# A change to a kernel

A Trainium2 kernel in raw Bass. Each change is traced through the code before it is run; then its result is given, and at the end why.

## The inputs

From the reference program:

~~~python
D_MODEL = 1024
BATCH = 1
SEQ = 512
DEPTH = 2
N_A_LAYERS = DEPTH // 2
N_B_LAYERS = DEPTH - N_A_LAYERS
CONV_WIDTH = 3
D_FF = 2816
N_HEADS = 8
QK_NOPE_DIM = 128
QK_ROPE_DIM = 64
V_HEAD_DIM = 128
Q_LORA_RANK = 512
KV_LORA_RANK = 256
ROPE_THETA = 10000.0
RMS_EPS = 1e-6
Q_BLOCK = 128
DEPTH_2 = 1
HEAD_DIM = 64
A_GROUPS = 4
A_WIDTH = A_GROUPS * HEAD_DIM
CHUNK = 128
B_HEADS = 6
B_WIDTH = B_HEADS * HEAD_DIM
DIL_PAIRS = ((128, 1), (512, 4), (2048, 16))
C_HEADS_PER_GROUP = 2
C_GROUPS = len(DIL_PAIRS)
C_HEADS = C_GROUPS * C_HEADS_PER_GROUP
C_WIDTH = C_HEADS * HEAD_DIM
C_DILATIONS = tuple(d for (w, d) in DIL_PAIRS for _ in range(C_HEADS_PER_GROUP))
N_OFFSETS = DIL_PAIRS[0][0] // DIL_PAIRS[0][1] + 1
MIX_WIDTH = A_WIDTH + B_WIDTH + C_WIDTH
IN_WIDTH = 2 * A_WIDTH + 3 * B_WIDTH + 3 * C_WIDTH
EPS = 1e-6
N_MOD = 6
_drawn_inputs = setup_inputs
def setup_inputs(seed=0):
    out = dict(first_inputs(seed))
    for name, value in second_inputs(seed + 1).items():
        if name != "x":
            out[name + "_2"] = value
    return out
def setup_inputs(seed=0):
    import zlib
    import numpy as np
    out = dict(_drawn_inputs(seed))
    spreads = {}
    factors = {'b_mix_norm': 8.0,
     'b_q_norm': 8.0,
     'kv_in_norm': 8.0,
     'kv_norm': 8.0,
     'ffn_norm': 2.939,
     'g_sgu_2': 5.374,
     'conv_b_2': 4.281,
     'b_sp_2': 2.811}
    for name, (base, spread) in spreads.items():
        noise = np.random.default_rng([zlib.crc32(name.encode()), seed]).standard_normal(out[name].shape)
        drawn = base * np.exp(spread * noise) if base else spread * noise
        out[name] = __import__('jax').numpy.asarray(drawn.astype(out[name].dtype))
    for name, factor in factors.items():
        out[name] = (out[name] * factor).astype(out[name].dtype)
    return out
~~~

## The kernel

This version passes the check below. Parts that the changes do not touch are left out, as marked.

~~~python
from contextlib import ExitStack
import numpy as np
import concourse.bass as bass
from concourse import mybir
F32 = mybir.dt.float32
F32R = mybir.dt.float32r
I32 = mybir.dt.int32
BF16 = mybir.dt.bfloat16
ACT = mybir.ActivationFunctionType
ALU = mybir.AluOpType
AX_X = mybir.AxisListType.X
P = 128
D = 1024
KD = D // P
S = 512
# ... lines 16 to 24 left out
HD = 64
A_W, B_W, C_W = 256, 384, 384
# ... lines 27 to 32 left out
TILE = BLK * P
RAW = 4
SPL = 2
ADA = 3
CONV = 3
LINE = 4 * S
def vec_layout():
    at, out = 0, {}
    for name, n in (("a_mix", KD), ("a_conv", CONV * KD), ("b_mix", KD), ("q_norm", KQ), ("kv_in", KD),
# ... lines 42 to 47 left out
    out["width"] = at
    return out
def const_layout():
# ... lines 51 to 55 left out
    out["width"] = at
    return out
PHASES = (
    ("A_CH", 16, [1]), ("A_B", 8, [1]), ("A_OUT", 8, [1]),
    ("UP0", 2 * FF, [1]), ("DN0", 24, [0, 0, 1]),
    ("DKV", 3, [1]), ("DQ", 4, [1]), ("UKV", 4, [4]), ("UQ", 6, [2]), ("WO", 8, [1]),
    ("UP1", 2 * FF, [1]), ("DN1", 24, [0, 0, 1]),
    ("IN2", 8, [0, 0, 0, 4]), ("IN2R", 2, [1]), ("IN2F", 12, [1]), ("OUT2", 8, [1]), ("UP2", 2 * FF, [1]), ("DN2", 24, [0, 0, 1]),
)
def schedule():
    t0, m0, done_t, done_m, steps = {}, {}, [], [], 0
    for name, tiles, ends in PHASES:
        t0[name], m0[name] = len(done_t), len(done_m)
        for i in range(tiles):
            n = ends[i % len(ends)]
            for _ in range(n):
                steps += 1
                done_m.append(steps)
            steps += n == 0
# ... lines 75 to 81 stand in the diff
    return own
def build(nc, w_tiles, ada_tiles, c_in, x_in, vec_in, const_in, rope_in, mask_in, gsgu_in, wsp_in, pos_in, out):
    T0, M0, DONE_T, DONE_M = schedule()
    NT = len(DONE_T)
    BY_DVE = halves(T0)
    V = vec_layout()
    C = const_layout()
    ctx = ExitStack()
    with ctx:
        def sb(name, shape, dt=F32, stack=ctx, align=32):
            return stack.enter_context(nc.sbuf_tensor(name, shape, dt, align_bytes=align))
        def sem(name):
            return ctx.enter_context(nc.semaphore(name))
        vec = sb("vec", [P, -(-V["width"] // 16) * 16])
        cst = sb("cst", [P, C["width"]])
# ... lines 97 to 100 left out
        gsgu = sb("gsgu", [P, A_W])
        nt = sb("nt", [P, 8, 4])
        X = sb("X", [P, KD, S], align=LINE)
        XH = sb("XH", [P, KD, S], F32R, align=LINE)
        XL = sb("XL", [P, KD, S], F32R, align=LINE)
        raw = sb("raw", [P, RAW, TILE])
        WH = [sb(f"WH{i}", [P, TILE], F32R, align=LINE) for i in range(SPL)]
        WL = [sb(f"WL{i}", [P, TILE], F32R, align=LINE) for i in range(SPL)]
# ... lines 109 to 111 left out
        rbl = sb("rbl", [P, S])
# ... lines 113 to 172 left out
        vst = sb("vst", [P, 3, 4 * GROUPS], F32, st2)
        posi = sb("posi", [P, S], I32, st2)
        st2.close()
        st2 = ExitStack()
        ZB = [sb(f"ZB{i}", [P, 2, S], F32, st2) for i in range(6)]
        EB = [sb(f"EB{i}", [P, 2, S], F32, st2) for i in range(5)]
        st2.close()
        st2 = ExitStack()
        PC += [sb(f"PC{i}", [P, S + 2 * P], F32, st2) for i in (2, 3)]
        PCT = [sb(f"PCT{i}", [P, S + 2 * P], F32, st2) for i in range(4)]
        st2.close()
        st.close()
        MB = (AT[:, 0, :], SQ[:, 0, :], AT[:, 1, :], SQ[:, 1, :])
        PB = [SQ[:, 0, :], SQ[:, 1, :], RA[:, :], RB[:, :]]
        SB = (4, 5, 2, 3)
# ... lines 188 to 197 stand in the diff
        s_ada_in = [sem(f"s_ada_in{i}") for i in range(ADA)]
        s_ada = sem("s_ada")
        s_cact = sem("s_cact")
        s_set = sem("s_set")
        s_sq = sem("s_sq")
        s_acc = sem("s_acc")
        s_sq2 = sem("s_sq2")
        s_acc2 = sem("s_acc2")
        s_early = sem("s_early")
        s_ms = sem("s_ms")
        s_ssum = sem("s_ssum")
        s_root = sem("s_root")
        s_rb = sem("s_rb")
        s_dg = sem("s_dg")
        s_bc = sem("s_bc")
        s_xh = sem("s_xh")
        s_xl = sem("s_xl")
# ... lines 215 to 273 left out
        def vcol(name, i):
            first = V[name][0]
            return vec[:, first + i:first + i + 1] if isinstance(i, int) else vec[:, bass.ds(i + first, 1)]
        def cc(name):
            return cst[:, C[name][0]:C[name][0] + C[name][1]]
        def at(t, i):
            return t[:, i, :] if isinstance(i, int) else t[:, bass.ds(i, 1), :].rearrange("p a b -> p (a b)")
        def f32(ap):
            return ap.bitcast(F32)
        def low_done(t):
            mine = t in BY_DVE
            return (s_lov if mine else s_lo), sum((u in BY_DVE) == mine for u in range(t + 1))
        NORM_CHUNKS = [KD, KD, KD, KKV, KQ, KD, KD, KD, KD]
        N_A, N_F0, N_KV, N_LK, N_LQ, N_F1, N_FIN, N_F2, N_END = range(9)
        SQ0 = [sum(NORM_CHUNKS[:i]) for i in range(10)]
        APART = (N_FIN, N_F2, N_END)
        ACC0 = [sum(NORM_CHUNKS[:i]) - sum(n < i for n in APART) for i in range(10)]
        E_A, E_F0, E_KV, E_Q, E_F1, E_M2, E_F2 = range(7)
        XL0 = [KD * e for e in range(E_M2 + 1)] + [KD * E_M2 + KD // 2]
        RB_AT = {n: i for i, n in enumerate((N_A, N_F0, N_KV, N_LK, N_F1))}
        XLP0 = {E_M2: 0, E_F2: KD // 2}
        NB_KV, NB_Q, NB_M2, NB_F2 = 0, KKV, KKV + KQ, KKV + KQ + KD
        N_TOK = 2 * (A_W // P) + C_W // P + B_W // P
# ... lines 297 to 302 stand in the diff
            return bank[:, :].rearrange("p (g q) -> p g q", g=2)
        def block_a(a):
            return a // 8 * 2 + a % 2, a % 8 // 2
        STEPS_B = [(c, kb) for c in range(B_HEADS // 2) for kb in (3, 2, 1, 0)]
        BLOCKS_B = len(STEPS_B)
        KEYS_AT = N_TOK + 2 * (B_W // P)
        BESIDE = {KEYS_AT + 2 * i: i for i in range(3)}
        BANK_Z, BANK_R, BANK_B = (4, 5), (6, 7), (1, 0, 2)
        def both(banks, a, b):
            return PS[:, banks[0] * S:(banks[1] + 1) * S].rearrange("p (c s) -> p c s", s=S)[:, :, a:b]
        BANKS_Z, BANKS_T, BANK_C = (0, 3), 5, (7, 2)
        def two_banks(first):
            return PS[:, first * S:first * S + S + 2 * P]
        PAIR_END = [4 * c + 3 for c in range(B_HEADS // 2)]
        class Chain:
            def __init__(self, eng, s):
# ... lines 319 to 344 left out
            if chain:
                chain.n += times * per
        @block.sync
        def _(sp):
            def load(t):
                slot = t % RAW
                if t >= RAW:
                    sp.wait_ge(*low_done(t - RAW))
                sp.dma_start(raw[:, slot, :], w_tiles[t]).then_inc(s_raw[slot], 16)
            def load_ada(n, m):
                if m == 0:
                    sp.wait_ge(s_hl, FF * (n + 1))
                else:
                    sp.wait_ge(s_ada, ADA * (KD * n + m))
                for q in range(ADA):
# ... lines 360 to 369 stand in the diff
                    load_crow()
                if t == T0["UP1"] + RAW:
                    sp.wait_ge(s_ol, HEADS)
                    load_crow()
                for n in range(2):
                    down = t - T0[f"DN{n}"]
                    if down == 5:
                        load_ada(n, 0)
                    elif down >= 6 and down % 3 == 0 and down <= 3 * KD:
                        load_ada(n, down // 3 - 1)
                if t == T0["DN0"] + 3 * KD + 2:
                    sp.wait_ge(s_ada, ADA * KD)
                    for half in range(2):
                        sp.dma_start(trig[:, half, :], rope_in[half]).then_inc(s_in["rope"], 16)
            for m in range(KD):
                sp.wait_ge(s_fin, m + 1)
                sp.dma_start(out[:, m, :], X[:, m, :]).then_inc(s_out, 16)
            sp.wait_ge(s_out, 16 * KD)
        @block.gpsimd
        def _(pool):
            def lo(t, k):
                if isinstance(t, int) and t in BY_DVE:
                    return
                pool.wait_ge(s_hi, t + 1)
                nc.gpsimd.tensor_tensor(WL[k % SPL][:, :], raw[:, k, :], f32(WH[k % SPL][:, :]),
                                        ALU.subtract).then_inc(s_lo, 1)
            def modulated(e):
                for k in range(1, KD, 2):
                    pool.wait_ge(s_xh, KD * e + k + 1)
                    nc.gpsimd.tensor_tensor(XL[:, k, :], MB[k % 4], f32(XH[:, k, :]), ALU.subtract)\
                        .then_inc(s_xlp, 1)
            def lo_tiles(first, end):
                start = -(-first // RAW) * RAW
                for t in range(first, min(start, end)):
                    lo(t, t % RAW)
                def four(i):
                    for k in range(RAW):
                        lo(i * RAW + (start + k), k)
                rounds = max(0, (end - start) // RAW)
                repeat(pool, rounds, four, peel=rounds)
                for t in range(start + rounds * RAW, end):
                    lo(t, t % RAW)
            lo_tiles(0, T0["IN2"] + SPL)
            modulated(E_M2)
            pool.wait_ge(s_in["wsp"], 16)
            nc.gpsimd.affine_select(out=WS[:, :, :], in_=WS[:, :, :], compare_op=ALU.is_ge, fill=0.0, base=0,
                                    pattern=[[0, GROUPS], [1, P]], channel_multiplier=-1).then_inc(s_ws, 1)
            lo_tiles(T0["IN2"] + SPL, T0["UP2"] + SPL)
            modulated(E_F2)
            lo_tiles(T0["UP2"] + SPL, NT)
# ... lines 420 to 430 stand in the diff
                nc.scalar.activation(WH[t % SPL][:, :], raw[:, slot, :], ACT.Copy).then_inc(s_hi, 1)
            def ahead(t, i=0, per=0):
                if not isinstance(i, int) or t + i * per + SPL < NT:
                    act.wait_ge(s_pe, i * per + DONE_T[t])
                    hi(t + SPL, i, per)
            def apart():
                act.wait_ge(s_set, 1)
            def square(n, m, k, src):
                act.wait_ge(s_acc, m + (ACC0[n] - 1))
                nc.scalar.activation(SQ[:, k % 2, :], src, ACT.Square).then_inc(s_sq, 1)
            def token_root(n, dim=D):
                if n in APART:
                    act.wait_ge(s_ms, 1 + APART.index(n))
                else:
                    act.wait_ge(s_ssum, n + 1)
# ... lines 446 to 451 left out
            def residual(phase, tiles_per_m, gname, n, second=False):
                per = 4 * tiles_per_m
                def body(i):
                    for k in range(4):
# ... lines 456 to 462 left out
                        if gname:
                            nc.scalar.activation(at(XH, m), at(X, m), ACT.Copy, scale=vcol(gname, m))\
                                .then_inc(s_xh, 1)
                        nc.scalar.activation(SQ[:, k % 2, :], at(X, m), ACT.Square).then_inc(s_sq, 1)
                        if second:
                            act.wait_ge(s_acc2, m + 1)
                            apart()
                            nc.scalar.activation(AT[:, k % 2, :], at(X, m), ACT.Square, scale=vcol("final", m))\
# ... lines 471 to 474 left out
            def up(f, phase, bias):
# ... lines 476 to 485 left out
                def body(i):
# ... lines 487 to 489 left out
                            hidden_hi(jj - 1)
                        ahead(t, i, 4)
                        newest_tap(M, i, CG, TG, jj)
                        act.wait_ge(s_gc, jj + (FF * f + 1))
                        apart()
                        nc.scalar.activation(CG[:, :], CG[:, :], ACT.Silu, bias=vcol("conv_b", jj) if bias else 0.0)\
                            .then_inc(s_sg, 1)
                        ahead(t + 1, i, 4)
                        if j or not isinstance(i, int):
                            act.wait_ge(s_hl, jj + FF * f)
                        newest_tap(M + 1, i, CU, TU, jj + FF)
                    if isinstance(i, int) and f < 2:
                        act.wait_ge(s_in["c"], 16 * (f + 1))
                        nc.scalar.activation(crow, crow, ACT.Silu).then_inc(s_cact, 1)
                nc.scalar.preload_act_table(ACT.Silu)
# ... lines 505 to 524 stand in the diff
                        root(N_A, D, rb)
                    if not isinstance(i, int) or k > 0:
                        ahead(T0["A_CH"] + k, i, 4)
            repeat(act, 4, a_ch, peel=1)
            def a_b(i):
                for k in range(4):
                    ahead(T0["A_B"] + k, i, 4)
                    act.wait_ge(s_y, i * 4 + (k + 1))
                    apart()
                    nc.scalar.activation(at(MH, i * 4 + k), CU[:, :], ACT.Copy).then_inc(s_yh, 1)
            repeat(act, 2, a_b)
            residual("A_OUT", 1, "ffn_norm0", N_F0)
            root(N_F0, D, rb)
            up(0, "UP0", False)
            residual("DN0", 3, "kv_in", N_KV)
            ahead(T0["DKV"])
            root(N_KV, D, rb)
            for m in range(KD):
                nc.scalar.activation(QXH[:, m, :], X[:, m, :], ACT.Copy, scale=vcol("b_mix", m)).then_inc(s_xh, 1)
# ... lines 544 to 549 left out
            root(N_LK, KV_LORA, rbl)
# ... lines 551 to 563 left out
            for k in range(2, 4):
                if k == 2:
                    for m in range(KQ):
                        act.wait_ge(s_nb, NB_Q + m + 1)
                        nc.scalar.activation(XH[:, m, :], QL[:, m, :], ACT.Copy, scale=vcol("q_norm", m))\
# ... lines 569 to 575 left out
            def block_exp(a):
                L = (block_a(a)[1] + 1) * P
# ... lines 578 to 583 left out
            def block_norm(b):
                L = (block_a(b)[1] + 1) * P
# ... lines 586 to 603 left out
            act.dma_start(MK[:, :], mask_in.bitcast(BF16)).then_inc(s_in["mask"], 16)
            act.dma_start(WS[:, :, :], wsp_in).then_inc(s_in["wsp"], 16)
            act.dma_start(posi[:, :], pos_in).then_inc(s_in["pos"], 16)
            act.wait_ge(s_ms, 1)
            nc.scalar.activation(nt[:, 2:4, :], nt[:, 0:2, :], ACT.Sqrt, scale=1.0 / D).then_inc(s_root, 1)
            def modulated(nb0, shift):
                for m in range(KD):
                    act.wait_ge(s_nb, nb0 + m + 1)
                    b = mod[:, shift * KD + m:shift * KD + m + 1]
                    if m % 2 == 0:
                        nc.scalar.activation(XH[:, m, :], MB[m % 4], ACT.Identity, bias=b).then_inc(s_xh, 1)
                    else:
                        ch.link(nc.scalar.activation(MB[m % 4], MB[m % 4], ACT.Identity, bias=b))
                        nc.scalar.activation(XH[:, m, :], MB[m % 4], ACT.Copy).then_inc(s_xh, 1)
# ... lines 618 to 622 left out
            def pair_hi(c):
                act.wait_ge(s_bo, PAIR_END[c] + 1)
                nc.scalar.activation(XH[:, 2 + c, :], ps[BANK_B[c]][:, :], ACT.Copy).then_inc(s_y2h, 1)
# ... lines 626 to 660 left out
            def class_hi(r):
                act.wait_ge(s_co, 2 * r + 2)
                nc.scalar.activation(XH[:, 5:8, r::4],
# ... lines 664 to 675 left out
            for b in range(len(BESIDE), BLOCKS_B + 3):
                stick(b)
                if b == 5:
                    for c in range(A_W // P):
                        act.wait_ge(s_aux, AUX_YA + c + 1)
                        nc.scalar.activation(XH[:, c, :], ps[2 + c][:, :], ACT.Copy).then_inc(s_y2h, 1)
# ... lines 682 to 702 left out
        def _(dve):
# ... lines 704 to 722 left out
            def product(M, i=0, per=0):
                dve.wait_ge(s_pe, i * per + DONE_M[M])
# ... lines 725 to 742 left out
            def residual(phase, tiles_per_m, e, gname, n, gate=None, modulation=None, second=False, then=None):
                per = 4 * tiles_per_m
                def body(i):
                    for k in range(4):
# ... lines 747 to 751 left out
                        if gate is None:
                            ins = v.tensor_tensor(at(X, m), bank, at(X, m), ALU.add)
                        else:
                            g = gm[:, gate, m:m + 1] if isinstance(m, int) else \
                                gm[:, gate, :][:, bass.ds(m, 1)]
                            ins = v.scalar_tensor_tensor(at(X, m), bank, g, at(X, m), ALU.mult, ALU.add)
                        ins.then_inc(s_ev, 1)
                        if gname:
                            lo_half(at(XH, m), at(XL, m), at(X, m), vcol(gname, m), (s_xh, m + (KD * e + 1)), s_xl)
                        if n in APART and m == KD - 1:
                            early_sums(n)
                            if then is not None:
                                low(then, 0)
                            continue
                        add_square(n, m, k)
                        if second:
                            dve.wait_ge(s_sq2, m + 1)
                            dve.wait_ge(s_acc2, m + 2)
                            v.tensor_tensor(rbl[:, :], rbl[:, :], AT[:, k % 2, :], ALU.add).then_inc(s_acc2, 1)
# ... lines 771 to 775 left out
            def low(t, i):
                dve.wait_ge(s_hi, i * 4 + (t + 1))
                v.tensor_tensor(WL[t % SPL][:, :], raw[:, t % RAW, :], f32(WH[t % SPL][:, :]),
                                ALU.subtract).then_inc(s_lov, 1)
            def up(f, phase, deferred):
# ... lines 781 to 797 left out
                def body(i):
                    for j in range(2):
                        t, M, jj = T0[phase] + 2 * j, M0[phase] + 2 * j, i * 2 + j
                        taps = i * 4 + (2 * FF * f + 2 * j)
                        evict(M, i, TG)
                        if j or not isinstance(i, int):
                            hidden_lo(jj - 1)
                        low(t + SPL, i)
                        older_taps(CG, TG, jj, taps + 1, lambda ins: ins.then_inc(s_gc, 1))
                        evict(M + 1, i, TU)
                        low(t + 1 + SPL, i)
                        older_taps(CU, TU, jj + FF, taps + 2, ch.link)
                        dve.wait_ge(s_sg, jj + (FF * f + 1))
                        if deferred:
                            ins = v.tensor_tensor(CU[:, :], CU[:, :], CG[:, :], ALU.mult)
                        else:
                            ins = v.scalar_tensor_tensor(CU[:, :], CU[:, :], vcol("conv_b", jj + FF), CG[:, :],
                                                         ALU.add, ALU.mult)
# ... lines 816 to 825 stand in the diff
            def a_ch(i):
                for k in range(2):
                    for half, dst in enumerate((CG, CU)):
                        M = M0["A_CH"] + 2 * k + half
                        product(M, i, 4)
                        v.tensor_tensor(dst[:, :], ps[M % 4][:, :], rb[:, :], ALU.mult).then_inc(s_ev, 1)
                    dve.wait_ge(s_ev, i * 4 + (M + 1))
                    ch.link(v.tensor_tensor(TG[:, 2:S + 2], CG[:, :], CU[:, :], ALU.mult))
                    conv(at(CV, i * 2 + k), TG, "a_conv", i * 2 + k, KD, ch.link)
            repeat(dve, 4, a_ch, ch, 8)
            def a_b(i):
                for k in range(4):
                    j, M = i * 4 + k, M0["A_B"] + k
                    product(M, i, 4)
                    v.tensor_tensor(CG[:, :], ps[M % 4][:, :], rb[:, :], ALU.mult).then_inc(s_ev, 1)
# ... lines 841 to 879 left out
            def rope(M, dst, scale=1.0):
# ... lines 881 to 885 left out
            for m in range(KD):
                lo_half(QXH[:, m, :], QXL[:, m, :], X[:, m, :], vcol("b_mix", m), (s_xh, KD * E_Q + m + 1), s_xl)
# ... lines 888 to 897 left out
            v.reciprocal(rbl[:, :], rbl[:, :]).then_inc(s_rb, 1)
            dve.wait_ge(s_rb, RB_AT[N_LK] + 1)
            for m in range(KKV):
                v.tensor_tensor(CL[:, m, :], CL[:, m, :], rbl[:, :], ALU.mult).then_inc(s_nb, 1)
# ... lines 902 to 914 left out
            def key_rope(j):
# ... lines 916 to 920 left out
                elif j == 2:
# ... lines 922 to 925 left out
            for t in range(HEADS // 2):
# ... lines 927 to 942 left out
                if t == 2:
                    for m in range(KQ):
                        lo_half(XH[:, m, :], XL[:, m, :], QL[:, m, :], vcol("q_norm", m), (s_lh, KKV + m + 1), s_ll)
            dve.wait_ge(s_in["rope"], 32)
            for p in range(HEADS // 2):
                rope(M0["UQ"] + p, QR[:, p, :])
# ... lines 949 to 954 left out
            dve.wait_ge(s_in["const"], 16)
# ... lines 956 to 962 left out
            def block_max(a):
                L = (block_a(a)[1] + 1) * P
# ... lines 965 to 971 left out
            def block_copy(b):
                L = (block_a(b)[1] + 1) * P
# ... lines 974 to 997 left out
            for half in range(2):
                v.memset(rbl[:, half * (S // 2):(half + 1) * (S // 2)], 0.0).then_inc(s_acc2, 1)
# ... lines 1000 to 1002 left out
            b0 = V["b_ada"][0]
            ch.link(v.tensor_tensor(mod[:, :], mod[:, :], vec[:, b0:b0 + 6 * KD], ALU.add))
            for row, (part, g) in enumerate(((1, "g_mix"), (4, "g_ffn"))):
                ch.step(v.scalar_tensor_tensor(gm[:, row, :], mod[:, part * KD:(part + 1) * KD], 1.0,
                                               vec[:, V[g][0]:V[g][0] + KD], ALU.add, ALU.mult))
            for row, part in ((2, 2), (3, 5)):
                ch.link(v.tensor_scalar(gm[:, row, :], mod[:, part * KD:(part + 1) * KD], 1.0, None, ALU.add))
            ch.link(v.tensor_tensor(gm[:, 0, :], gm[:, 0, :], vec[:, V["final"][0]:V["final"][0] + KD], ALU.mult))
# ... lines 1011 to 1018 left out
            def modulated(e, nb0, row, shift, r):
                for m in range(KD + 1):
                    if m < KD:
                        if m >= 4 and m % 2 == 0:
                            dve.wait_ge(s_xl, XL0[e] + m // 2 - 1)
                        elif m >= 4:
                            dve.wait_ge(s_xlp, XLP0[e] + m // 2 - 1)
                        v.scalar_tensor_tensor(MB[m % 4], X[:, m, :], gm[:, row, m:m + 1], r[:, :],
                                               ALU.mult, ALU.mult).then_inc(s_nb, 1)
                    k = m - 1
                    if k >= 0 and k % 2 == 0:
                        dve.wait_ge(s_xh, KD * e + k + 1)
                        v.scalar_tensor_tensor(XL[:, k, :], MB[k % 4],
                                               mod[:, shift * KD + k:shift * KD + k + 1], f32(XH[:, k, :]),
                                               ALU.add, ALU.subtract).then_inc(s_xl, 1)
            modulated(E_M2, NB_M2, 0, 0, ps[4])
            dve.wait_ge(s_bc, 3)
            def first_result(m):
                ch.step(v.scalar_tensor_tensor(X[:, m, :], X[:, m, :], vcol("final", m), ps[7][:, :],
# ... lines 1038 to 1044 left out
            def positions():
                dve.wait_ge(s_in["pos"], 16)
                ch.link(v.tensor_copy(rbl[:, :], posi[:, :]))
                ch.link(v.tensor_scalar(rbl[:, :], rbl[:, :], vcol("inv_freq", 0), None, ALU.mult))
            def angle(dst, quarter):
                ch.link(v.tensor_scalar(acc[:, :], rbl[:, :], 1.0 / two_pi, quarter, ALU.mult, ALU.add))
                ch.link(v.tensor_scalar(acc[:, :], acc[:, :], magic, None, ALU.add))
                ch.link(v.tensor_scalar(acc[:, :], acc[:, :], -magic, None, ALU.add))
                ch.link(v.scalar_tensor_tensor(dst[:, :], acc[:, :], -part1, rbl[:, :], ALU.mult, ALU.add))
# ... lines 1054 to 1057 left out
            def in_tile(k):
# ... lines 1059 to 1064 left out
                elif k in (8, 9):
                    to_aux(k - 8, M0["IN2R"] + k - 8)
                elif k < N_TOK:
                    pass
                elif k < KEYS_AT:
# ... lines 1070 to 1072 left out
                else:
                    if k == KEYS_AT:
                        dve.wait_ge(s_trig, 2)
                    rope(M, FT[:, k - KEYS_AT, :], scale=QK_SCALE if k < KEYS_AT + 3 else 1.0)
# ... lines 1077 to 1082 left out
            def v_norm():
# ... lines 1084 to 1087 left out
                dve.wait_ge(s_in["gsgu"], 16)
                v.tensor_tensor(VN[:, :, :], VN[:, :, :], gsgu[:, :].unsqueeze(1).to_broadcast([P, 4, A_W]),
# ... lines 1090 to 1116 left out
            def pair_lo(c):
                dve.wait_ge(s_y2h, 2 + c + 1)
                v.tensor_tensor(XL[:, 2 + c, :], ps[BANK_B[c]][:, :], f32(XH[:, 2 + c, :]), ALU.subtract)\
# ... lines 1120 to 1151 left out
            def class_lo(r):
                dve.wait_ge(s_y2h, 5 + r + 1)
                v.tensor_tensor(XL[:, 5:8, r::4], ps[BANK_C[r % 2]][:, 0:3 * P].rearrange("p (c q) -> p c q", c=3),
                                f32(XH[:, 5:8, r::4]), ALU.subtract).then_inc(s_y2l, 1)
# ... lines 1156 to 1168 left out
            for b in range(len(BESIDE), BLOCKS_B + 3):
# ... lines 1170 to 1172 left out
                if b == 6:
                    for c in range(A_W // P):
                        dve.wait_ge(s_y2h, c + 1)
                        v.tensor_tensor(XL[:, c, :], ps[2 + c][:, :], f32(XH[:, c, :]), ALU.subtract)\
# ... lines 1177 to 1207 left out
            for m in range(KD):
                v.scalar_tensor_tensor(X[:, m, :], X[:, m, :], vcol("g_final", m), ps[4][:, :], ALU.mult, ALU.mult)\
                    .then_inc(s_fin, 1)
        @block.tensor
        def _(pe):
            mm = nc.tensor.matmul
            def tile_ready(t, i=0, per=0):
                s, n = low_done(t)
                pe.wait_ge(s, i * per + n)
            def bank_free(M, i=0, per=0):
                if M >= 4:
                    pe.wait_ge(s_ev, i * per + (M - 3))
                elif not isinstance(i, int) or i > 0:
                    pe.wait_ge(s_ev, i * per + (M - 3))
            def dot(bank, t, blk, xh, xl, first, last):
                h = WH[t % SPL][:, blk * P:(blk + 1) * P]
                lo = WL[t % SPL][:, blk * P:(blk + 1) * P]
                mm(bank, h, xh, start=first, stop=False)
                mm(bank, h, xl, start=False, stop=False)
                return mm(bank, lo, xh, start=False, stop=last)
            def wide(t, M, i=0, per=0, before=None, src=(XH, XL), ready=True, within=None):
                if ready:
                    tile_ready(t, i, per)
                bank_free(M, i, per)
                for k in range(KD):
                    if before:
                        before(k)
                    last = dot(ps[M % 4][:, :], t, k, src[0][:, k, :], src[1][:, k, :], k == 0, k == KD - 1)
                    if within is not None and k == 5:
                        sum_squares(within)
                last.then_inc(s_pe, 1)
            def two_tiles(t, M, before):
                tile_ready(t)
                tile_ready(t + 1)
                bank_free(M)
                bank_free(M + 1)
                for j, k in ((0, 0), (0, 1), (1, 0), (0, 2), (1, 1), (0, 3), (0, 4), (1, 2), (0, 5), (1, 3), (0, 6),
# ... lines 1245 to 1247 left out
                    last = dot(ps[(M + j) % 4][:, :], t + j, k, XH[:, k, :], XL[:, k, :], k == 0, k == KD - 1)
                    if k == KD - 1:
                        last.then_inc(s_pe, 1)
            def inputs(e):
                if e < E_M2:
                    return lambda k: pe.wait_ge(s_xl, KD * e + k + 1)
                return lambda k: pe.wait_ge(s_xlp, XLP0[e] + k // 2 + 1) if k % 2 else \
                    pe.wait_ge(s_xl, XL0[e] + k // 2 + 1)
            def sum_squares(n):
                pe.wait_ge(s_acc, ACC0[n + 1])
                mm(ps[4][:, :], cc("ones"), acc[:, :], start=True, stop=True).then_inc(s_ssum, 1)
            def token_squares(src, col, bank=ps[4], signal=s_ssum):
                for n in range(4):
                    last = mm(bank[:, col + n:col + n + 1], src[:, n * P:(n + 1) * P], cc("ones")[:, 0:1],
                              start=True, stop=True)
                last.then_inc(signal, 1)
            def spread(count, bank, row):
                pe.wait_ge(s_dg, count)
                for n in range(4):
# ... lines 1267 to 1279 stand in the diff
                    wide(T0["A_B"] + k, M0["A_B"] + k, i, 4)
            repeat(pe, 2, a_b)
            def out_product(phase, src, ready):
                def body(i):
                    for k in range(4):
                        wide(T0[phase] + k, M0[phase] + k, i, 4, ready if k == 0 else None, src)
                repeat(pe, KD // 4, body)
            out_product("A_OUT", (MH, ML), lambda k: pe.wait_ge(s_yl, k + 1))
            def up(f, phase, e, n):
                def body(i):
                    start = isinstance(i, int)
                    for k in range(4):
                        if start:
                            tile_ready(T0[phase] + k)
                        else:
                            tile_ready(T0[phase] + 4 + k, i - 1, 4)
                        if start and n is None and k < 2:
                            if k == 0:
                                two_tiles(T0[phase], M0[phase], inputs(e))
                            continue
                        wide(T0[phase] + k, M0[phase] + k, i, 4, inputs(e) if start and k == 0 else None, ready=False,
                             within=n if start and k == 0 else None)
                repeat(pe, FF // 2, body, peel=1)
            def down(f, phase):
                def body(i):
                    for k in range(4):
                        M = M0[phase] + k
                        bank_free(M, i, 4)
                        for j in range(3):
                            t = T0[phase] + 3 * k + j
                            if isinstance(i, int):
                                tile_ready(t + 12 * i)
                            else:
                                tile_ready(t + 12, i - 1, 12)
# ... lines 1314 to 1318 left out
                            last.then_inc(s_pe, 1)
# ... lines 1320 to 1329 left out
            def token_dot(bank, t, blk, width, xh, xl, first, last):
                h = WH[t % SPL][:, blk * width:(blk + 1) * width]
                lo = WL[t % SPL][:, blk * width:(blk + 1) * width]
                mm(bank, xh, h, start=first, stop=False)
                mm(bank, xl, h, start=False, stop=False)
                return mm(bank, xh, lo, start=False, stop=last)
            def token_group(t0, m0, tiles, width, rows, ready=None):
                per = KD // tiles
                for tt in range(tiles):
                    tile_ready(t0 + tt)
                    def step(n, kk):
# ... lines 1341 to 1343 left out
                        if n == 0 and ready:
                            ready(k)
                        return token_dot(ps[M % 4][:, 0:width], t0 + tt, kk, width, XH[:, k, rows(n)], XL[:, k, rows(n)],
                                         k == 0, k == KD - 1)
                    if tt < tiles - 1:
# ... lines 1349 to 1351 left out
                        last.then_inc(s_pe, 1)
                    else:
                        for n in range(4):
                            for kk in range(per):
                                last = step(n, kk)
                            last.then_inc(s_pe, 1)
            for k in range(3):
                wide(T0["DKV"] + k, M0["DKV"] + k, before=inputs(E_KV) if k == 0 else None,
                     within=N_KV if k == 0 else None)
            for k in range(KQ):
                wide(T0["DQ"] + k, M0["DQ"] + k, before=inputs(E_Q) if k == 0 else None, src=(QXH, QXL),
                     within=N_LK if k == 1 else None)
            for t in range(HEADS // 2):
                tile_ready(T0["UKV"] + t)
                for j in range(4):
# ... lines 1367 to 1377 left out
                    last.then_inc(s_pe, 1)
# ... lines 1379 to 1383 left out
            for t in range(6):
                tile_ready(T0["UQ"] + t)
                for j in range(2):
                    M = M0["UQ"] + 2 * t + j
                    bank_free(M)
                    for k in range(KQ):
                        if t == 0 and j == 0:
                            pe.wait_ge(s_ll, KKV + k + 1)
                        last = dot(ps[M % 4][:, :], T0["UQ"] + t, KQ * j + k, XH[:, k, :], XL[:, k, :],
                                   k == 0, k == KQ - 1)
                    last.then_inc(s_pe, 1)
# ... lines 1395 to 1397 left out
            for a in range(BLOCKS_A + 4):
                if a < BLOCKS_A and a % 2 == 0:
                    for c in (a, a + 1):
# ... lines 1401 to 1404 left out
                        mm(bank[:, 0:L], QN[:, h, qb * P:L], KN[:, h, 0:L], start=True, stop=False)
                        mm(bank[:, L - P:L], mask16[:, 0, :], mask16[:, 1, :], start=False, stop=False,
                           skip_group_check=True)
                    for c in (a, a + 1):
                        h, qb = block_a(c)
                        L, half, bank = (qb + 1) * P, h % 2 * HD, ps[SB[c % 4]]
                        mm(bank[:, 0:L], QR[half:half + HD, h // 2, qb * P:L], KR[half:half + HD, 0:L],
# ... lines 1412 to 1422 left out
                if 0 <= b:
# ... lines 1424 to 1428 left out
                    for kb in range(qb + 1):
                        last = mm(ps[qb // 2][:, at_q:at_q + P], VT[:, h, kb * P:(kb + 1) * P],
# ... lines 1431 to 1438 left out
            token_squares(rbl, 4, ps[5], s_early)
# ... lines 1440 to 1460 left out
            def products(b):
# ... lines 1462 to 1467 left out
                for i in range(2):
                    half = i * HD
                    mm(ps[BANK_Z[i]][:, 0:N], FT[half:half + HD, 9 + c, kb * P:(kb + 1) * P],
                       FT[half:half + HD, 6 + c, kb * P:S], start=True, stop=True)
                for i in range(2):
                    last = mm(ps[BANK_Z[i]][:, 0:P], mask16[:, 0, :], mask16[:, 2, :], start=False, stop=True,
                              skip_group_check=True)
                last.then_inc(s_z, 1)
            def suffix_sums(b):
# ... lines 1477 to 1481 left out
                for i in range(2):
                    bank = ps[BANK_R[i]]
                    if kb < 3:
                        mm(bank[:, (kb + 1) * P:S], cc("strict"), EB[(b - 1) % 5][:, i, 0:N - P], start=False, stop=True,
                           skip_group_check=True)
                    last = mm(bank[:, kb * P:S], cc("tri"), EB[b % 5][:, i, 0:N], start=kb == 3, stop=True,
                              skip_group_check=True)
                last.then_inc(s_r, 1)
            def values(b):
# ... lines 1491 to 1497 left out
                for i in range(2):
                    half = i * HD
                    last = mm(ps[BANK_B[c]][half:half + HD, kb * P:S],
# ... lines 1501 to 1503 left out
            def window_logits(r):
                for first in BANKS_Z:
                    mm(ps[first], mask16[:, 0, :], MK[:, r * S:(r + 1) * S], start=True, stop=False,
                       skip_group_check=True)
                    mm(ps[first + 1][:, 0:2 * P], mask16[:, 0, :], MK[:, 4 * S:4 * S + 2 * P], start=True, stop=False,
                       skip_group_check=True)
                for i, first in enumerate(BANKS_Z):
                    half = i * HD
                    mm(ps[first], FT[half:half + HD, 0, r::4], FT[half:half + HD, 3, :], start=False, stop=True,
                       skip_group_check=True)
                for g in (1, 2):
                    for i, first in enumerate(BANKS_Z):
                        half = i * HD
                        last = mm(ps[first + 1][:, (g - 1) * P:g * P], FT[half:half + HD, g, r::4],
                                  FT[half:half + HD, 3 + g, r::4], start=False, stop=True, skip_group_check=True)
# ... lines 1519 to 1522 left out
            for k in range(n_in):
                if k in (0, 4):
                    token_group(T0["IN2"] + k, M0["IN2"] + k, 4, S, block_of, inputs(E_M2) if k == 0 else None)
                elif k in (8, 9):
                    wide(T0["IN2R"] + k - 8, M0["IN2R"] + k - 8)
                elif k >= N_TOK:
                    wide(T0["IN2F"] + k - N_TOK, M0["IN2F"] + k - N_TOK)
                if k in (9, 10):
                    turn(k - 9, M0["IN2R"] + k - 9)
                if k == 12:
                    pe.wait_ge(s_ws, 1)
                    pe.wait_ge(s_vn, 1)
                    for g in range(GROUPS):
                        last = mm(MIXED[g // 2][:, (g % 2) * 256:(g % 2) * 256 + 256]
# ... lines 1537 to 1546 left out
            for b in range(len(BESIDE) + 1, BLOCKS_B + 4):
                stick(b)
                if b == BLOCKS_B + 2:
                    pe.wait_ge(s_qk, 1 + HEADS // 2 + 2 * (C_W // P))
                    pe.wait_ge(s_in["mask"], 16)
# ... lines 1552 to 1562 left out
            def window_values(r):
# ... lines 1564 to 1566 left out
                for kb in range(4):
                    for u, half in units:
                        mm(dst[half:half + HD, 0:P], CV0[:, kb, half:half + HD],
                           PCT[u % 4][:, kb * P:(kb + 1) * P], start=kb == 0, stop=kb == 3, skip_group_check=True)
                for g in (1, 2):
                    for u, half in units:
                        last = mm(dst[half:half + HD, g * P:(g + 1) * P],
                                  CV12[:, r, (g - 1) * P + half:(g - 1) * P + half + HD],
# ... lines 1575 to 1587 left out
            out_product("OUT2", (XH, XL), lambda k: pe.wait_ge(s_y2l, 5 if k < 5 else 9))
# ... lines 1589 to 1600 left out
def constants():
    C = const_layout()
    i = np.arange(P)
    c = np.zeros((P, C["width"]), np.float32)
# ... lines 1605 to 1616 left out
    rope = np.stack([np.cos(ang).T[row], np.sin(ang).T[row] * sign[:, None]]).astype(np.float32)
    inv2 = (np.float32(THETA) ** (-np.arange(0, HD, 2, dtype=np.float32) / np.float32(HD))).astype(np.float32)
    mask1 = np.zeros((P, 4, S), np.float32)
# ... lines 1620 to 1626 left out
    mask = np.concatenate([mask1.reshape(P, 4 * S), mask2], 1).astype(np.float32)
    return c, rope, (mask.view(np.uint32) >> 16).astype(np.uint16), inv2[row][:, None], sign[:, None]
def kernel(**inputs):
    import concourse.bacc as _bacc
    from concourse.bass_utils import run_bass_kernel_spmd as _run
    a = {k: np.asarray(v) for k, v in inputs.items()}
    const, rope, mask, inv2, sign = constants()
# ... lines 1634 to 1636 left out
    V = vec_layout()
    parts = {
        "a_mix": chunks(a["a_mix_norm"]), "a_conv": chunks(a["a_conv"]), "b_mix": chunks(a["b_mix_norm"]),
# ... lines 1640 to 1647 left out
    vec = np.ascontiguousarray(np.concatenate([parts[n] for n in V if n != "width"], axis=1))
    assert vec.shape == (P, V["width"])
    def tiles(w, cols=None):
# ... lines 1651 to 1653 left out
        if kc > BLK:
            pad = -kc % BLK
            t = np.concatenate([t, np.zeros((n, pad, P, P), t.dtype)], axis=1)
        t = t.reshape(-1, BLK, P, P).transpose(0, 2, 1, 3)
        return t.reshape(-1, P, TILE)
    def rows_first(w, cols, width):
        w = w[:, cols]
        per = BLK * P // width
        t = w.reshape(-1, per, P, w.shape[1] // width, width).transpose(3, 0, 2, 1, 4)
# ... lines 1663 to 1687 left out
    arrays = {
        "w_tiles": w_all, "ada_tiles": np.ascontiguousarray(a["w_ada_2"][0].T).reshape(6 * KD, P, D),
        "c_in": np.ascontiguousarray(np.broadcast_to(a["c_2"][0], (P, D))),
        "x_in": np.ascontiguousarray(a["x"][0].T.reshape(KD, P, S).transpose(1, 0, 2)),
        "vec_in": vec, "const_in": const, "rope_in": rope, "mask_in": mask,
        "gsgu_in": np.ascontiguousarray(np.broadcast_to(a["g_sgu_2"][0], (P, A_W))),
# ... lines 1694 to 1704 left out
~~~

## The check

Each version is built for the chip and then run in the instruction-level simulator with its race detector on. The run must end, and the outputs must be finite and agree with the reference within bounds. A version can fail by a data race, a semaphore race, a deadlock, NaN or inf, wrong values, a read of memory that it has not written, or a refusal by the build. The simulator fills memory that was never written with NaN and refuses most reads of bytes that still belong to an earlier tile.

## Change 1, to the kernel above

~~~diff
--- before.py
+++ after.py
@@ -75,7 +75,7 @@
             done_t.append(steps)
     return t0, m0, done_t, done_m
 def halves(t0):
-    own = set()
+    own = {0, 1}
     for name in ("UP0", "UP1", "UP2"):
         own |= set(range(t0[name] + SPL, t0[name] + SPL + 2 * FF))
     own |= {t0["IN2"] + 1, t0["UP2"] + 1}
@@ -188,10 +188,11 @@
         PS = ctx.enter_context(nc.psum_tensor("ps", [P, 8 * S], F32))
         ps = [PS[:, i * S:(i + 1) * S] for i in range(8)]
         MIXED = (ps[7], ps[4])
-        s_in = {n: sem(f"s_in_{n}") for n in ("x0", "x1", "x2", "x3", "c", "vec", "const", "rope", "gsgu", "wsp", "mask", "pos")}
+        s_in = {n: sem(f"s_in_{n}") for n in ("x0", "x1", "x2", "x3", "c", "gain", "vec", "const", "rope", "gsgu", "wsp", "mask", "pos")}
         s_raw = [sem(f"s_raw{i}") for i in range(RAW)]
         s_hi = sem("s_hi")
         s_lo = sem("s_lo")
+        s_zero = sem("s_zero")
         s_lov = sem("s_lov")
         s_pe = sem("s_pe")
         s_ev = sem("s_ev")
@@ -297,6 +298,7 @@
         AUX_YA = 2
         V_GROUP = S // VD
         BLOCKS_A = 4 * HEADS
+        GAIN = V["b_mix"][0]
         def pair_half(t, p, half):
             return t[:, 2 * p:2 * p + 2, half * 2 * P:(half + 1) * 2 * P]
         def by_head(bank):
@@ -360,10 +362,15 @@
                     sp.dma_start(ADA_SLOT[q], ada_tiles[ADA * (KD * n + m) + q]).then_inc(s_ada_in[q], 16)
             def load_crow():
                 sp.dma_start(crow, c_in).then_inc(s_in["c"], 16)
-            for k in range(RAW):
+            load(0)
+            for m in (1, 3):
+                sp.dma_start(X[:, 2 * m:2 * m + 2, :], x_in[:, 2 * m:2 * m + 2, :]).then_inc(s_in[f"x{m}"], 16)
+            for k in range(1, RAW):
                 load(k)
-                if k < 2:
-                    sp.dma_start(X[:, 4 * k:4 * k + 2, :], x_in[:, 4 * k:4 * k + 2, :]).then_inc(s_in[f"x{2 * k}"], 16)
+                if k == 2:
+                    sp.dma_start(cst[:, :], const_in).then_inc(s_in["const"], 16)
+            sp.dma_start(vec[:, GAIN:V["width"]], vec_in[:, GAIN:V["width"]]).then_inc(s_in["vec"], 16)
+            sp.dma_start(gsgu[:, :], gsgu_in).then_inc(s_in["gsgu"], 16)
             for t in range(RAW, NT):
                 load(t)
                 if t == T0["A_OUT"]:
@@ -420,11 +427,9 @@
         @block.scalar
         def _(act):
             ch = Chain(act, s_act)
-            act.dma_start(vec[:, 0:V["width"]], vec_in).then_inc(s_in["vec"], 16)
-            for m in (1, 3):
+            act.dma_start(vec[:, 0:GAIN], vec_in[:, 0:GAIN]).then_inc(s_in["gain"], 16)
+            for m in (0, 2):
                 act.dma_start(X[:, 2 * m:2 * m + 2, :], x_in[:, 2 * m:2 * m + 2, :]).then_inc(s_in[f"x{m}"], 16)
-            act.dma_start(cst[:, :], const_in).then_inc(s_in["const"], 16)
-            act.dma_start(gsgu[:, :], gsgu_in).then_inc(s_in["gsgu"], 16)
             def hi(t, i=0, per=0):
                 slot = t % RAW
                 act.wait_ge(s_raw[slot], i * (16 * per // RAW) + 16 * (t // RAW + 1))
@@ -505,20 +510,20 @@
                 repeat(act, FF // 2, body, peel=1)
                 hidden_hi(FF - 1)
             hi(0)
-            act.wait_ge(s_in["vec"], 16)
+            act.wait_ge(s_in["gain"], 16)
             for m in range(KD):
                 if m % 2 == 0:
                     act.wait_ge(s_in[f"x{m // 2}"], 16)
                 nc.scalar.activation(XH[:, m, :], X[:, m, :], ACT.Copy, scale=vcol("a_mix", m)).then_inc(s_xh, 1)
-                if m == 3:
-                    hi(1)
+            hi(1)
             for m in range(KD):
                 if m >= 2:
                     act.wait_ge(s_acc, m - 1)
                 nc.scalar.activation(SQ[:, m % 2, :], X[:, m, :], ACT.Square).then_inc(s_sq, 1)
-                if m == 4:
+                if m == 1:
                     ahead(T0["A_CH"])
             act.wait_ge(s_set, 1)
+            act.wait_ge(s_in["vec"], 16)
             def a_ch(i):
                 for k in range(4):
                     if isinstance(i, int) and k == 2:
@@ -816,10 +821,14 @@
                         ins.then_inc(s_h, 1)
                 repeat(dve, FF // 2, body, ch, 6, peel=1)
                 hidden_lo(FF - 1)
+            v.memset(rbl[:, :], 0.0).then_inc(s_zero, 1)
             ch.link(v.memset(acc[:, :], 0.0))
             zero_pads()
             for m in range(KD):
+                if m == 2:
+                    low(0, 0)
                 lo_half(XH[:, m, :], XL[:, m, :], X[:, m, :], vcol("a_mix", m), (s_xh, m + 1), s_xl)
+            low(1, 0)
             for m in range(KD):
                 add_square(N_A, m, m)
             inverse(N_A, rb)
@@ -1267,13 +1276,48 @@
                     last = mm(bank[:, n * P:(n + 1) * P], nt[:, row, n:n + 1].to_broadcast([P, P]), cc("ident"),
                               start=True, stop=True)
                 last.then_inc(s_bc, 1)
+            pe.wait_ge(s_zero, 1)
+            zeros = rbl[:, :].bitcast(BF16)
+            for _ in range(12):
+                mm(ps[7][:, :], zeros[:, 0:P], zeros[:, 0:S], start=True, stop=True)
+            def first_tile():
+                def half(w, k):
+                    return w[0][:, k * P:(k + 1) * P]
+                pe.wait_ge(s_hi, 1)
+                for k in range(KD + 3):
+                    if k < KD:
+                        pe.wait_ge(s_xh, k + 1)
+                        mm(ps[0][:, :], half(WH, k), XH[:, k, :], start=k == 0, stop=False)
+                    if 1 <= k <= KD:
+                        pe.wait_ge(s_xl, k)
+                        mm(ps[0][:, :], half(WH, k - 1), XL[:, k - 1, :], start=False, stop=False)
+                    if k == 3:
+                        tile_ready(0)
+                    if k >= 3:
+                        last = mm(ps[0][:, :], half(WL, k - 3), XH[:, k - 3, :], start=False, stop=k == KD + 2)
+                last.then_inc(s_pe, 1)
+            def low_last(t):
+                def half(w, k):
+                    return w[t % SPL][:, k * P:(k + 1) * P]
+                pe.wait_ge(s_hi, t + 1)
+                for k in range(KD):
+                    mm(ps[t][:, :], half(WH, k), XH[:, k, :], start=k == 0, stop=False)
+                    mm(ps[t][:, :], half(WH, k), XL[:, k, :], start=False, stop=False)
+                tile_ready(t)
+                for k in range(KD):
+                    last = mm(ps[t][:, :], half(WL, k), XH[:, k, :], start=False, stop=k == KD - 1)
+                last.then_inc(s_pe, 1)
             def a_ch(i):
                 start = isinstance(i, int)
                 for k in range(4):
-                    wide(T0["A_CH"] + k, M0["A_CH"] + k, i, 4, inputs(E_A) if start and k == 0 else None)
-                    if start and k == 2:
-                        pe.wait_ge(s_in["const"], 16)
-                        sum_squares(N_A)
+                    if start and k == 0:
+                        first_tile()
+                    elif start and k == 1:
+                        low_last(1)
+                    else:
+                        if start and k == 2:
+                            pe.wait_ge(s_in["const"], 16)
+                        wide(T0["A_CH"] + k, M0["A_CH"] + k, i, 4, within=N_A if start and k == 2 else None)
             repeat(pe, 4, a_ch, peel=1)
             def a_b(i):
                 for k in range(4):
~~~

### Trace

1. The hunks in order.
 - `halves`: `own` starts as {0, 1}, so tiles 0 and 1 join `BY_DVE`. This changes `low_done`, hence `s_lo` and `s_lov` counts.
 - Semaphores: `s_in["gain"]` and `s_zero` are added.
 - `GAIN = V["b_mix"][0]`.
 - Sync queue: load(0), X chunks x1 and x3, loads 1 and 2, const, load 3, the tail of `vec`, then `gsgu`.
 - Scalar queue: `vec[:, 0:GAIN]`, then x0 and x2.
 - Scalar compute: it waits on gain, `hi(1)` moves after all eight XH, `ahead` moves to m == 1, and a vec wait is added.
 - Vector: memset of `rbl` with `s_zero`, `low(0, 0)` at m == 2, `low(1, 0)` after the loop.
 - Tensor: 12 warm-up matmuls into ps[7], `first_tile` into ps[0], `low_last(1)` into ps[1], and `sum_squares` moved inside the third tile.

2. Split of `vec`. a_mix has 8 columns and a_conv 24, so GAIN = 32. The first reader is the XH activation with `vcol("a_mix", m)`, behind `act.wait_ge(s_in["gain"], 16)`. Does the Vector engine read it unordered? `lo_half` waits on `s_xh` at m + 1, which follows the gain wait. a_conv also lies below 32. Later columns, such as ffn_norm0, are read by Vector after `s_xh` increments that Scalar makes behind its new `s_in["vec"]` wait. This closes.

3. X chunks. Sync writes X[:, 2:4] with x1 and X[:, 6:8] with x3; Scalar writes X[:, 0:2] with x0 and X[:, 4:6] with x2. The waits `s_in[f"x{m // 2}"]` at m = 0, 2, 4, 6 name the same four chunks. Each semaphore has one DMA of 16. The const DMA is waited for before the third tile, in which `cc("ones")` is used; `gsgu` keeps its wait in `v_norm`.

4. Warm-up. `rbl` is 512 fp32, viewed as 1024 bf16; the slices 0:128 and 0:512 fit. `s_zero` orders the memset before the reads. ps[7] gets 512 fp32, one bank, with start=True each time. `rbl` is next written around N_LK, behind PE increments that follow these matmuls. No unordered access is seen there.

5. The first tile on TensorE. k = 0 starts ps[0]; k = 1 to 8 add XL[k-1] after `s_xl` reaches k; at k = 3 `tile_ready(0)` waits for `s_lov` at 1; k = 3 to 10 add WL blocks 0 to 7, with stop at k = 10. Vector reaches `low(0, 0)` after two `lo_half` calls and needs `s_hi` at 1, given by `hi(0)`. `s_pe` becomes 1.

6. Does the moved `ahead` lock up? Scalar produces XH 0 to 7 and `hi(1)`, then squares 0 and 1, then waits for `s_pe` at 1. TensorE needs only XH, XL, WH[0] and WL[0] for that, behind the warm-up's `s_zero`, and Vector gives XL and `low(0, 0)` without any square. `hi(2)` follows. `low(1, 0)` needs `s_hi` at 2, already given. `low_last(1)` waits for `s_hi` 2 and `s_lov` 2, and `s_pe` becomes 2.

7. Tiles 2 and 3 of trip 0. Pool skips 0 and 1 and handles tile 2 as its first increment: `low_done(2)` gives (`s_lo`, 1), which agrees. Pool's write into WL[0] follows `hi(3rd)`, itself behind `s_pe` 1, so TensorE has read the old contents. `sum_squares(N_A)` needs `s_acc` at 8; the squares do not depend on tile 2's product, so it is met. Tile 3 waits for `s_lo` 2; `hi(3)` comes from `ahead` at k = 1, before the root. Trip 0 finishes with `s_pe` = 4.

8. Loads. `load(4)` waits for `low_done(0)` = (`s_lov`, 1), met by `low(0, 0)`. `load(5)` waits for `s_lov` 2. `load(6)` waits for `s_lo` 1. These use integer tiles and agree with who handles them.

9. Trips 1 to 3 on TensorE. The call is `wide(T0["A_CH"] + k, M0["A_CH"] + k, i, 4, ...)`, with the phase's base tile and the trip as a scaled addition. A_CH is the first phase, so T0 is 0. Inside, `s, n = low_done(t)` is taken for t = k alone, then `pe.wait_ge(s, i * per + n)`. Does the base tile still stand for tiles 4, 8 and 12?
 - k = 0, trip 1: `low_done(0)` is now (`s_lov`, 1), so the wait is `s_lov` at 4 + 1 = 5. The tile used is 4.
 - Tile 4 is not in `BY_DVE`; Pool makes its low half and increments `s_lo`, the third increment there.
 - k = 2, trip 1: (`s_lo`, 1) gives 5; Pool's tiles 2, 3, 4, 5, 6 make 5, so only k = 0 and 1 are off.
 - Before the change `low_done(0)` gave (`s_lo`, 1), and tile 4 was the fifth `s_lo` increment, which matched.

10. Can `s_lov` reach 5 by another path? Its increments come from `low`. By then Vector has issued `low(0, 0)` and `low(1, 0)`: value 2. The remaining DVE tiles are those of UP0 and later, from T0["UP0"] + 2 on. Vector first runs its own `a_ch`, where `product(M, i, 4)` at trip 1 waits for `s_pe` at 4 + DONE_M[0] = 5. `s_pe` stays at 4, because TensorE stands at the wait before tile 4. Scalar's `ahead(0, 1, 4)` also waits for `s_pe` 5. Pool waits for further `s_hi`. No engine can supply the missing increments.

11. Does the hidden `repeat` matter? Whether trip 1 arrives as an integer or a register, `tile_ready` computes i * 4 + n on the same semaphore, and `start and k == 0` covers at most the integer trips. If trips were all integers, `first_tile` would itself be run again at trip 1, but the peel of 1 and the register tests in the code point to a register. The `up` body, by contrast, uses `tile_ready(T0[phase] + 4 + k, i - 1, 4)` after its peeled trip, taking a base that has the right owner; `a_ch` has no such shift.

12. Forecast: the start-up paths, DMA splits and warm-up look ordered. The certain fault is the wait on `s_lov` at 5 for tile 4, while its value can only be 2; TensorE, Vector and Scalar then stand still. It is met on every schedule, so a hang is expected. A small doubt remains over how the builder takes the bf16 view of `rbl`.

Verdict before the run: it deadlocks (chance of passing: 3 in 100).

### Result

The version deadlocked.

~~~text
DeadlockException: Deadlock detected!
simulate(): machine quiescent with 18 timeline(s) still parked — deadlock:
  core 0 I-10634: parked on SemWait { wait: SyncWait { sync_type: semaphore, id: 121, ant_name: Some("s_pe"), wait_mode: sem_ge_reg, wait_value: None, wait_reg: Some("Activation_tmp_1111") }, receive_overhead_ns: 4 }
  core 0 I-3030: parked on SemWait { wait: SyncWait { sync_type: semaphore, id: 121, ant_name: Some("s_pe"), wait_mode: sem_ge_reg, wait_value: None, wait_reg: Some("DVE_tmp_3027") }, receive_overhead_ns: 7 }
  core 0 I-5580: parked on SemWait { wait: SyncWait { sync_type: semaphore, id: 120, ant_name: Some("s_lov"), wait_mode: sem_ge_reg, wait_value: None, wait_reg: Some("PE_tmp_5576") }, receive_overhead_ns: 12 }
  core 0 I-733: parked on SemWait { wait: SyncWait { sync_type: semaphore, id: 117, ant_name: Some("s_hi"), wait_mode: sem_ge_imm, wait_value: Some(7), wait_reg: None }, receive_overhead_ns: 35 }
[cut]
~~~

## Trying a fix

Steps 9 and 10 found this: I-5580 is TensorE, parked on `s_lov` for tile 4, whose `low_done(0)` owner came from `{0, 1}`. The `s_pe` waits and Pool's `s_hi` wait for 7 follow. The message is cut. The rolled trips of `a_ch` need a base tile that Pool owns.

~~~diff
--- before.py
+++ after.py
@@ -1318,5 +1318,10 @@
                         if start and k == 2:
                             pe.wait_ge(s_in["const"], 16)
-                        wide(T0["A_CH"] + k, M0["A_CH"] + k, i, 4, within=N_A if start and k == 2 else None)
+                        if start:
+                            tile_ready(T0["A_CH"] + k)
+                        else:
+                            tile_ready(T0["A_CH"] + 4 + k, i - 1, 4)
+                        wide(T0["A_CH"] + k, M0["A_CH"] + k, i, 4, ready=False,
+                             within=N_A if start and k == 2 else None)
             repeat(pe, 4, a_ch, peel=1)
             def a_b(i):
~~~

At trip 1 the waits become `s_lo` at 3, 4, 5 and 6, exactly Pool's counts after tiles 4 to 7; each later trip adds 4. `up` already uses this form with `i - 1`. `A_B` and `A_OUT` keep Pool-owned bases. Bank waits and tile weights are untouched. The risk left is a race that the hang hid, in the split of `vec` or in the `rbl` warm-up, where some readers are not printed. Chance of passing: 88 in 100.

The patched version passed the check.

The pass confirms that the rolled trips of `a_ch` wait on Pool's `s_lo` and the simulator found no race behind the hang; the patched version was not run on a chip. The patch cures the fault and gives up nothing: `first_tile`, `low_last` and the warm-up stay, and each rolled wait of `a_ch` now stands for the tile used. No printed place needs the same mend. The DMA split and the warm-up were not tested alone.

## Why change 1 failed

The rule comes from `low_done` and `tile_ready`: a base stepped by `i * per` holds only if the base tile has the same owner as the later tiles and that owner's count grows by `per` with each trip. Before the change tiles 0 and 1 were Pool's, like the rest of A_CH, so the peeled trip's tile could stand for every trip. A chip would likely hang too (not run); the Trainium skill's page on debugging hangs lists unsatisfiable semaphore waits as a cause.

The trace in hindsight. The forecast was right. Steps 9 and 10 decided it, and they hold. Step 11 reasoned around the left-out body of `repeat`; the register waits in the message settle that the later trips use a register. Its claim that an integer trip 1 would compute the same wait is false for k = 0 and 1, where `first_tile` and `low_last` would run instead; this did not touch the forecast. The message gives a register for the `s_lov` wait and no value, so the 5 and tile 4 come from the code. Step 4's statement that `rbl` "is next written around N_LK" rests partly on left-out lines. The doubt over the bf16 view of `rbl` is settled for build and simulator: the patched version keeps the view and passed.

To carry over. When a few first tiles move to another engine's semaphore, recompute every loop wait formed as first-trip count plus trip times step, and check that the first trip's tile has the same owner as the later ones and that this owner's count grows by exactly the step from each trip to the next.
